# A change to a kernel

A Trainium2 kernel in raw Bass. Each change is traced through the code before it is run; then its result is given, and at the end why.

## The inputs

From the reference program:

~~~python
D_MODEL = 1024
BATCH = 1
SEQ = 512
DEPTH = 1
HEAD_DIM = 64
N_HEADS_A = 8
N_KV_A = 2
GROUP_A = N_HEADS_A // N_KV_A
N_HEADS_B = 8
WINDOW = 128
WIN_BLOCK = 128
T5_BUCKETS = 32
T5_MAX_DIST = 128
GRID_W = 64
NA_ROWS = 8
NA_COLS = 16
PEER_HEADS = 8
PEER_KEYS = 128
N_EXPERTS = PEER_KEYS * PEER_KEYS
PEER_QDIM = 256
PEER_HALF = PEER_QDIM // 2
PEER_TOPK = 16
PEER_CHUNK = 128
EPS = 1e-6
NEG = -1e30
W_QA = N_HEADS_A * HEAD_DIM
W_KVA = N_KV_A * HEAD_DIM
W_B = N_HEADS_B * HEAD_DIM
D_MIX = W_QA + W_B
D_IN = W_QA + 2 * W_KVA + 3 * W_B
IN_SPLITS = [W_QA, W_QA + W_KVA, W_QA + 2 * W_KVA, W_QA + 2 * W_KVA + W_B, W_QA + 2 * W_KVA + 2 * W_B]
A_Q_HEADS = 8
A_KV_HEADS = 2
A_GROUP = A_Q_HEADS // A_KV_HEADS
B_HEADS = 4
B_V_DIM = 2 * HEAD_DIM
A_Q = A_Q_HEADS * HEAD_DIM
A_KV = A_KV_HEADS * HEAD_DIM
B_QK = B_HEADS * 2 * HEAD_DIM
B_V = B_HEADS * B_V_DIM
MIX_WIDTH = A_Q + B_V
IN_WIDTH = A_Q + 2 * A_KV + 2 * B_QK + B_V
D_FF = 4 * D_MODEL
ROPE_THETA = 10000.0
def setup_inputs(seed=0):
    out = dict(first_inputs(seed))
    for name, value in second_inputs(seed + 1).items():
        if name != "x":
            out[name + "_2"] = value
    return out
def setup_inputs(seed=0):
    import zlib
    import numpy as np
    out = dict(_drawn_inputs(seed))
    spreads = {}
    factors = {'norm1_g': 4.501,
     'sink_a': 8.0,
     'out_norm_a': 4.168,
     'out_norm_b': 4.125,
     'a_q_norm_g_2': 8.0,
     'a_k_norm_g_2': 8.0,
     'b_q_norm_g_2': 5.29,
     'b_k_norm_g_2': 7.051,
     'lambda_q1_2': 5.926,
     'lambda_k1_2': 4.593,
     'lambda_q2_2': 4.564,
     'lambda_k2_2': 8.0}
    for name, (base, spread) in spreads.items():
        noise = np.random.default_rng([zlib.crc32(name.encode()), seed]).standard_normal(out[name].shape)
        drawn = base * np.exp(spread * noise) if base else spread * noise
        out[name] = __import__('jax').numpy.asarray(drawn.astype(out[name].dtype))
    for name, factor in factors.items():
        out[name] = (out[name] * factor).astype(out[name].dtype)
    return out
~~~

## The kernel

This version passes the check below. Parts that the changes do not touch are left out, as marked.

~~~python
from contextlib import ExitStack
import numpy as np
import concourse.bass as bass
from concourse import mybir
F32 = mybir.dt.float32
U32 = mybir.dt.uint32
BF16 = mybir.dt.bfloat16
F32R = mybir.dt.float32r
ALU = mybir.AluOpType
ACT = mybir.ActivationFunctionType
AX = mybir.AxisListType
D = 1024
S = 512
NT = 4
KB = 256
EPS = 1e-6
NEG = -1e30
LOW = -3.0e38
RING = 6
D_FF = 4096
LAMBDA_INIT = 0.8 - 0.6 * 1.0
class Lane:
    def __init__(self, sem, eng, serial=False):
        self.sem = sem
        self.eng = eng
        self.serial = serial
        self.count = 0
        self.waited = {}
    def wait(self, *tokens):
        for token in tokens:
            if token is None:
                continue
            if isinstance(token, list):
                self.wait(*token)
                continue
            sem, value = token
            if self.waited.get(sem.name, 0) < value:
                self.waited[sem.name] = value
                if self.eng is not None:
                    self.eng.wait_ge(sem, value)
    def do(self, fn, *waits, apart=False):
        self.wait(*waits)
        if self.serial and self.count and not apart:
            self.wait((self.sem, self.count))
        self.count += 1
        if self.eng is not None:
            fn(self.eng).then_inc(self.sem, 1)
        return (self.sem, self.count)
    def quiet(self, fn, *waits):
        self.wait(*waits)
        if self.eng is not None:
            fn(self.eng)
class Landing:
    def __init__(self, sem):
        self.sem = sem
        self.count = 0
    def load(self, lane, out, in_, *waits):
        lane.wait(*waits)
        self.count += 16
        if lane.eng is not None:
            lane.eng.dma_start(out, in_).then_inc(self.sem, 16)
        return (self.sem, self.count)
    def gather(self, lane, out, table, idx, *waits):
        lane.wait(*waits)
        self.count += 16
        if lane.eng is not None:
            lane.eng.indirect_dma_start(out, None, table, bass.IndirectOffsetOnAxis(ap=idx, axis=0)).then_inc(self.sem, 16)
        return (self.sem, self.count)
class Bank:
    def __init__(self, t):
        self.t = t
        self.drained = []
        self.held = False
N_DMA_SEMS = 64
PARTS = [(kb, 16) for kb in (36, 52, 92, 180)] + [(kb, 8) for kb in (60, 68, 76, 84, 92, 100, 108, 116, 124, 164, 172, 180, 188)]
def block_program(nc, a, out):
    with ExitStack() as ctx:
        sems = {n: ctx.enter_context(nc.semaphore(n)) for n in ("pe", "act", "dve", "pool")}
        dma_sems = [ctx.enter_context(nc.semaphore(f"dma{n}")) for n in range(N_DMA_SEMS)]
        parts = {}
        for kb, size in PARTS:
            with nc.sbuf_tensor(f"before{kb}_{size}", [128, kb * KB], F32):
                with nc.sbuf_tensor(f"part{kb}_{size}", [128, size * KB], F32R) as t:
                    parts[kb, size] = t[:, :]
        arena_t = ctx.enter_context(nc.sbuf_tensor("arena", [128, 196 * KB], F32))
        smalls_t = ctx.enter_context(nc.sbuf_tensor("smalls", [128, 8 * KB + 128], F32))
        uint_t = ctx.enter_context(nc.sbuf_tensor("uint", [128, 768], U32))
        psum = [ctx.enter_context(nc.psum_tensor(f"bank{n}", [128, 512], F32)) for n in range(8)]
        mem = (sems, dma_sems, arena_t[:, :], parts, smalls_t[:, :], uint_t[:, :], psum)
        block = ctx.enter_context(nc.Block())
        @block.sync
        def _(e):
            plan(a, out, mem, "sp", e)
        @block.scalar
        def _(e):
            plan(a, out, mem, "act", e)
        @block.vector
        def _(e):
            plan(a, out, mem, "dve", e)
        @block.gpsimd
        def _(e):
            plan(a, out, mem, "pool", e)
        @block.tensor
        def _(e):
            plan(a, out, mem, "pe", e)
def plan(a, out, mem, live, eng):
# ... lines 107 to 111 left out
    sp = Lane(None, eng if live == "sp" else None)
    names = [0]
    def landing():
        names[0] += 1
        return Landing(dma_sems[names[0] - 1])
    def at(kb, words):
        lo = int(kb * KB)
        return arena[:, lo:lo + words]
    banks = [Bank(t) for t in psum]
    turn = [0]
    def bank(among=(2, 3, 4, 5, 6, 7)):
        while True:
            turn[0] += 1
            b = banks[among[turn[0] % len(among)]]
            if not b.held:
                return b
    def hold():
        b = bank()
        b.held = True
        return b
    def release(b, t):
        b.held = False
        b.drained = [t]
    x = at(0, 4096).rearrange("p (i d) -> p i d", i=NT)
    slot = [at(16 + 4 * n, 1024) for n in range(5)]
    w_raw = [at(36 + 8 * n, 2048) for n in range(3)]
    ada_w = [at(108 + 8 * n, 2048).rearrange("p (k n) -> p k n", k=8) for n in range(8)]
    qz = at(124, 16 * 512).rearrange("p (m z t) -> p m z t", m=8, z=2)
    kT = at(156, 5 * 512).rearrange("p (m t) -> p m t", m=5)
    v1 = at(166, 4 * 640).rearrange("p (i n) -> p i n", i=NT)
    hT = [parts[kb, 16].rearrange("p (k t) -> p k t", k=8) for kb in (92, 180)]
# ... lines 143 to 145 left out
    keysT = [at(84, 1024), at(104, 1024)]
    o = at(180, 4096).rearrange("p (i d) -> p i d", i=NT)
    prob = [at(108 + 2 * n, 512) for n in range(4)]
    probT = [at(116 + 2 * n, 512).rearrange("p (k q) -> p k q", k=4) for n in range(3)]
# ... lines 150 to 159 left out
    used = [0]
    def small(words):
        lo = used[0]
        used[0] += words
        assert used[0] <= 8 * KB + 128
        return smalls[:, lo:lo + words]
    ident = small(128)
    eps = small(1)
    one = small(128)
    brow = [at(176 + n, 256) if n < 4 else at(24 + n, 256) for n in range(8)]
    c_col = small(8)
    c_tmp = small(8)
    sink = small(8)
    gain_o = small(8)
    stats = small(64)
    mx = small(64).rearrange("p (i h) -> p i h", i=NT)
    nm = small(64).rearrange("p (i h) -> p i h", i=NT)
    rs = small(64).rearrange("p (i h) -> p i h", i=NT)
    iota = small(16)
    gate_w = [small(128) for _ in range(2)]
    z = small(128)
    zg = small(128)
    diag = [at(16 + 0.5 * n, 128) for n in range(3)]
    top_i = uint[:, 0:256]
    top_c = uint[:, 256:384]
    tmp_u = uint[:, 384:512]
    idx = [uint[:, 512:640], uint[:, 640:768]]
    l_const = landing()
    l_x = [landing() for _ in range(NT)]
    l_c = landing()
    t_c = l_c.load(sp, c_col, a["c"])
    t_x = [l_x[i].load(sp, x[:, i, :], a["x"][128 * i:128 * i + 128, :]) for i in range(NT)]
    l_g1 = landing()
    t_g1 = l_g1.load(sp, slot[0], a["norm1_g"].partition_broadcast(128))
    l_const.load(act, ident, a["ident"])
    l_const.load(act, iota, a["iota"].partition_broadcast(128))
    l_const.load(act, sink, a["sink"].partition_broadcast(128))
    t_const = l_const.load(act, gain_o, a["gain_o"])
    t_ones = [dve.do(lambda e: e.memset(one, 1.0)), dve.do(lambda e: e.memset(eps, EPS))]
    t = act.do(lambda e: e.activation(c_tmp, c_col, ACT.Exp, scale=-1.0), t_c)
    t = dve.do(lambda e: e.tensor_scalar(c_tmp, c_tmp, 1.0, None, ALU.add), t, t_c)
    t = dve.do(lambda e: e.reciprocal(c_tmp, c_tmp), t)
    t_cs = dve.do(lambda e: e.tensor_tensor(c_tmp, c_tmp, c_col, ALU.mult), t)
    l_ada = [landing() for _ in range(8)]
    l_brow = [landing() for _ in range(8)]
    l_win = [landing() for _ in range(3)]
    ada_read = [None] * 8
    landed = {}
    def ada_place(n):
        return n if n < 8 else n % 2
    def load_ada(n):
        s = ada_place(n)
        cols = slice(256 * n, 256 * n + 256)
        tw = l_ada[s].load(sp, ada_w[s], a["w_ada"][:, cols].rearrange("(k p) n -> p k n", p=128), ada_read[s])
        tb = l_brow[s].load(sp, brow[s][0:1, :], a["b_ada"][:, cols], ada_read[s])
        landed[n] = [tw, tb]
    ada_sum = [at(32 + n, 256) for n in range(2)]
    sum_read = [None, None]
    summed = {}
    def ada_columns(n):
        s, v = ada_place(n), ada_sum[n % 2]
        t = dve.do(lambda e: e.tensor_scalar(v, ada_w[s][:, 0, :], c_tmp[:, 0:1], None, ALU.mult), landed[n], t_cs, sum_read[n % 2])
        for k in range(1, 8):
            t = dve.do(lambda e: e.scalar_tensor_tensor(v, ada_w[s][:, k, :], c_tmp[:, k:k + 1], v, ALU.mult, ALU.add), t)
        ada_read[s] = summed[n] = dve.do(lambda e: e.tensor_tensor(v[0:1, :], v[0:1, :], brow[s][0:1, :], ALU.add), t)
    def ada_total(n):
        b = bank()
        sum_read[n % 2] = pe.do(lambda e: e.matmul(b.t[:, 0:256], one, ada_sum[n % 2], start=True, stop=True),
                                summed[n], t_ones, b.drained)
        return b, sum_read[n % 2]
    def shift_chunk(n, dst, free):
        b, t = ada_total(n)
        b.drained = [act.do(lambda e: e.activation(dst, b.t[:, 0:256], ACT.Copy), t, free)]
        return b.drained[0]
    def scale_chunk(n, gain, free):
        b, t = ada_total(n)
        b.drained = [dve.do(lambda e: e.scalar_tensor_tensor(gain, b.t[:, 0:256], 1.0, gain, ALU.add, ALU.mult), t, free)]
        return b.drained[0]
    H = [slice(0, 512), slice(512, 1024)]
    Q = [slice(256 * n, 256 * n + 256) for n in range(4)]
    for n in range(8):
        load_ada(n)
    win_v = a["w_in"].rearrange("(k p) n -> p k n", p=128)
    raw_read = [None] * 3
    win_land = {}
    def load_win(c):
        if c < 9:
            win_land[c] = l_win[c % 3].load(sp, w_raw[c % 3].rearrange("p (k n) -> p k n", k=8),
                                            win_v[:, :, 256 * c:256 * c + 256], raw_read[c % 3])
    for c in range(3):
        load_win(c)
    t_ada = []
    for n in range(9):
        if n < 8:
            ada_columns(n)
        if n > 0:
            t_ada.append(shift_chunk(n - 1, slot[1][:, Q[n - 1]], None) if n < 5 else scale_chunk(n - 1, slot[0][:, Q[n - 5]], t_g1))
    ada_first = list(ada_read)
    load_ada(8)
    load_ada(9)
    def inverse_rms(ss, width, *waits):
        t = act.do(lambda e: e.activation(ss, ss, ACT.Sqrt, bias=eps, scale=1.0 / width), t_ones, *waits)
        return dve.do(lambda e: e.reciprocal(ss, ss), t)
    def inverse_rms_steps(ss, width, *waits):
        t = act.do(lambda e: e.activation(ss, ss, ACT.Sqrt, bias=eps, scale=1.0 / width), t_ones, *waits)
        yield
        return dve.do(lambda e: e.reciprocal(ss, ss), t)
    def sum_squares(src, scratch, dst, *waits):
        return act.do(lambda e: e.activation(scratch, src, ACT.Square, accum_out=dst), *waits)
    ss1 = stats[:, 0:4]
    for i in range(NT):
        t = sum_squares(x[:, i, :], slot[2], ss1[:, i:i + 1], t_x[i])
    t_r1 = inverse_rms(ss1, D, t)
    def transpose_blocks(src, n, copy_to, waits, lanes):
        done = []
        for f in range(0, n, 4):
            b = bank()
            m = min(4, n - f)
            for q in range(m):
                fn = lambda e, q=q: e.transpose(b.t[:, 128 * q:128 * q + 128], src[:, 128 * (f + q):128 * (f + q) + 128], ident)
                if q < m - 1:
                    pe.quiet(fn, waits, t_const, b.drained)
                else:
                    t = pe.do(fn, waits, t_const, b.drained)
            view = b.t[:, 0:128 * m].rearrange("p (k q) -> p k q", k=m)
            b.drained = [copy_to(f, m, view, t, lanes[(f // 4) % len(lanes)])]
            done += b.drained
        return done
    def copy(lane, dst, src, *waits):
        if lane is act:
            return act.do(lambda e: e.activation(dst, src, ACT.Copy), *waits)
        return dve.do(lambda e: e.tensor_copy(dst, src), *waits)
    def split(hi, lo, src, *waits, lane=dve):
        t = act.do(lambda e: e.activation(hi, src, ACT.Copy), *waits)
        return lane.do(lambda e: e.tensor_tensor(lo, src, hi.bitcast(F32), ALU.subtract), t, *waits)
    def product(out_ap, lhs, rhs, first, last_, waits, tell=False):
        pe.quiet(lambda e: e.matmul(out_ap, lhs[0], rhs[0], start=first, stop=False), waits)
        pe.quiet(lambda e: e.matmul(out_ap, lhs[0], rhs[1], start=False, stop=False))
        fn = lambda e: e.matmul(out_ap, lhs[1], rhs[0], start=False, stop=last_)
        if last_ or tell:
            return pe.do(fn)
        pe.quiet(fn)
    hn = [slot[2], at(172, 1024)]
    t_hn_read = [None, None]
    t_hT = []
    for i in range(NT):
        dst = hn[i % 2]
        t = dve.do(lambda e, i=i, dst=dst: e.scalar_tensor_tensor(dst, x[:, i, :], ss1[:, i:i + 1], slot[0], ALU.mult, ALU.mult),
                   t_r1, t_ada, t_x[i], t_hn_read[i % 2])
        t = dve.do(lambda e, dst=dst: e.tensor_tensor(dst, dst, slot[1], ALU.add), t)
        t_norm1 = t
        cols = slice(128 * i, 128 * i + 128)
        tt = transpose_blocks(dst, 8, lambda f, m, view, t, lane: split(
            hT[0][:, f:f + m, cols], hT[1][:, f:f + m, cols], view, t), [t], [act])
        t_hn_read[i % 2] = (pe.sem, pe.count)
        t_hT += tt
    t_zero = [pool.do(lambda e: e.memset(qz[64:128, :, 0, :], 0.0), ada_first), pool.do(lambda e: e.memset(qz[0:64, :, 1, :], 0.0))]
    l_g2 = landing()
    t_g2 = l_g2.load(sp, slot[0], a["norm2_g"].partition_broadcast(128), t_norm1)
    targets = [(slot[2], t_hn_read), (slot[1], t_norm1), (slot[0], t_g2), (slot[3], ada_first)]
    t_mod = [[], [], [], []]
    rest = list(range(8, 24))
    def begin_ada():
        if rest:
            n = rest[0]
            ada_columns(n)
            if n + 2 < 24:
                load_ada(n + 2)
    def end_ada():
        if rest:
            n = rest.pop(0)
            which = (n - 8) // 4
            dst, free = targets[which]
            fn = scale_chunk if which == 2 else shift_chunk
            t_mod[which].append(fn(n, dst[:, Q[n % 4]], free))
    t_q, t_k = [None] * 8, [None] * 5
    w_hi = [parts[60 + 8 * n, 8] for n in range(2)]
    w_lo = [parts[76 + 8 * n, 8] for n in range(2)]
    t_win, win_read = {}, [None] * 2
    def split_win(c):
        if c < 9:
            t_win[c] = raw_read[c % 3] = split(w_hi[c % 2], w_lo[c % 2], w_raw[c % 3], win_land[c], win_read[c % 2], lane=pool)
            load_win(c + 3)
    split_win(0)
    for c in range(9):
        split_win(c + 1)
        wv = [w[c % 2].rearrange("p (k n) -> p k n", k=8) for w in (w_hi, w_lo)]
        for m in (2 * c, 2 * c + 1):
            begin_ada()
            if m < 13:
                b = bank()
                for k in range(8):
                    t = product(b.t[:, :], [w[:, k, 128 * (m % 2):128 * (m % 2) + 128] for w in wv], [h[:, k, :] for h in hT],
                                k == 0, k == 7, [t_win[c], t_hT, b.drained])
                if m < 4 or 5 <= m < 9:
                    n = m if m < 4 else m - 1
                    act.do(lambda e: e.activation(qz[0:64, n, 0, :], b.t[0:64, :], ACT.Copy, scale=0.125), t, t_zero, ada_first)
                    t_q[n] = act.do(lambda e: e.activation(qz[64:128, n, 1, :], b.t[64:128, :], ACT.Copy, scale=0.125))
                    b.drained = [t_q[n]]
                else:
                    n = 0 if m == 4 else m - 8
                    t_k[n] = copy(dve, kT[:, n, :], b.t[:, :], t, t_hn_read, ada_first)
                    b.drained = [t_k[n]]
            else:
                lo, wd, tiles = (128, 128, range(NT)) if m == 13 else (0, 256, (0, 1) if m % 2 == 0 else (2, 3))
                dst = 0 if m == 13 else 128 + 256 * (c - 7)
                for i in tiles:
                    b = bank()
                    for k in range(8):
                        t = product(b.t[:, 0:wd], [h[:, k, 128 * i:128 * i + 128] for h in hT], [w[:, k, lo:lo + wd] for w in wv],
                                    k == 0, k == 7, [t_win[c], t_hT, b.drained])
                    t_v = copy(act, v1[:, i, dst:dst + wd], b.t[:, 0:wd], t, t_hn_read, ada_first)
                    b.drained = [t_v]
            end_ada()
        win_read[c % 2] = (pe.sem, pe.count)
    t_proj = (pe.sem, pe.count)
    assert not rest
    t_ada_read = ada_read + sum_read
    t_gate1, t_shift2, t_scale2, t_gate2 = t_mod
    l_wout, l_ba, l_keys = landing(), landing(), landing()
    t_ba = l_ba.load(sp, bias_a, a["bias_a"].rearrange("h p j -> p h j"), t_proj)
    t_wout = l_wout.load(act, w_out, a["w_out"].rearrange("(k p) n -> p k n", p=128), t_proj)
    l_bb = [landing() for _ in range(4)]
    bb_read = [None] * 4
    n_prob, n_probT = 4, 3
# ... lines 385 to 387 left out
    t_o = {}
    units = [(i, g, h) for i in range(NT) for g in (0, 1) for h in range(8)]
    def att_scores(u):
        i, g, h = units[u]
        lo, hi = (max(0, i - 1), min(NT - 1, i + 1)) if g == 0 else (0, NT - 1)
        nk = hi - lo + 1
        if g == 0:
            m, km, par = h % 4, 0, h // 4
            j0 = 128 * (lo - i + 1)
            bias, landed_b = bias_a[:, h, j0:j0 + 128 * nk], t_ba
        else:
            m, km, par = 4 + h // 2, 1 + h // 2, h % 2
            s = h % 4
            landed_b = l_bb[s].load(sp, bias_b[s], a["bias_b"][h, 128 * i:128 * i + 128, :], bb_read[s], t_proj)
            bias = bias_b[s]
        b = bank()
        t = pe.do(lambda e: e.matmul(b.t[:, 0:128 * nk], qz[:, m, par, 128 * i:128 * i + 128],
                                     kT[:, km, 128 * lo:128 * hi + 128], start=True, stop=True),
                  t_q[m], t_k[km], t_zero, b.drained)
        P = prob[u % n_prob][:, 0:128 * nk]
        c = 8 * g + h
        first = sink[:, h:h + 1] if g == 0 else LOW
        t = dve.do(lambda e: e.tensor_tensor_reduce(out=P, in0=b.t[:, 0:128 * nk], in1=bias, scale=1.0, scalar=first,
                                                    op0=ALU.add, op1=ALU.max, accum_out=mx[:, i, c:c + 1]),
                   t, landed_b, t_const, prob_read[u % n_prob])
        b.drained = [t]
        if g == 1:
            bb_read[s] = t
        t = dve.do(lambda e: e.tensor_scalar(nm[:, i, c:c + 1], mx[:, i, c:c + 1], -1.0, None, ALU.mult), t)
        return act.do(lambda e: e.activation(P, P, ACT.Exp, bias=nm[:, i, c:c + 1], accum_out=rs[:, i, c:c + 1]), t)
    def att_transpose(u, t):
        i, g, h = units[u]
        nk = (min(NT - 1, i + 1) - max(0, i - 1) + 1) if g == 0 else NT
        PT = probT[u % n_probT]
        tt = transpose_blocks(prob[u % n_prob], nk, lambda f, m, view, t, lane: copy(
            lane, PT[:, 0:m, :], view, t, probT_read[u % n_probT]), [t], [act if u % 2 else dve])
        prob_read[u % n_prob] = (pe.sem, pe.count)
        return tt
    def att_values(u, t):
        i, g, h = units[u]
        lo, hi = (max(0, i - 1), min(NT - 1, i + 1)) if g == 0 else (0, NT - 1)
        nk = hi - lo + 1
        if h == 0:
# ... lines 431 to 433 left out
        PT = probT[u % n_probT]
# ... lines 435 to 460 left out
    def sums(i):
        for g in (0, 1):
            t = sum_squares(o[:, i, 512 * g:512 * g + 512], junk[:, 0:512], ss_o[:, i, g:g + 1], t_o[i, g], t_proj)
        return t
    def mix(i, t_ro):
        for g in (0, 1):
            part = o[:, i, 512 * g:512 * g + 512]
            t = act.do(lambda e: e.activation(part, part, ACT.Copy, scale=ss_o[:, i, g:g + 1]), t_ro)
        mT = mixT[i % 2]
        def scaled(f, m, view, t, lane):
            gain = gain_o[:, f:f + m].unsqueeze(2).to_broadcast([128, m, 128])
            return dve.do(lambda e: e.tensor_tensor(mT[:, f:f + m, :], view, gain, ALU.mult), t, mixT_read[i % 2], t_const)
        mixed[i] = transpose_blocks(o[:, i, :], 8, scaled, [t], [dve]), (pe.sem, pe.count)
# ... lines 474 to 497 left out
    def outputs(tiles, t_ro):
        for i in tiles:
            if i not in mixed:
                mix(i, t_ro)
                yield
            if i + 1 in tiles:
                mix(i + 1, t_ro)
                yield
            yield from project_out(i)
    def inverse_rms_end(steps):
        try:
            next(steps)
        except StopIteration as end:
            return end.value
    prob_done, trans_done = {}, {}
    n_u = len(units)
# ... lines 514 to 529 left out
    t_att = (pe.sem, pe.count)
    l_wq = [landing() for _ in range(4)]
    wq_v = a["w_query"].rearrange("(k p) n -> p k n", p=128)
    t_wq = [l_wq[n].load(sp, w_q[:, :, 512 * n:512 * n + 512], wq_v[:, :, 512 * n:512 * n + 512], t_att) for n in range(4)]
    t_keys = [l_keys.load(sp, keysT[n], a["keysT"][:, 1024 * n:1024 * n + 1024], t_att, bb_read) for n in (0, 1)][-1]
    for _ in first_out:
        pass
    t_ro = inverse_rms_end(t_ro)
    other_out = outputs([2, 3], t_ro)
    h2T = at(172, 1024).rearrange("p (k q) -> p k q", k=8)
    top_v = small(256).rearrange("p (h b k) -> p h b k", h=8, b=2)
    top_f = small(256).rearrange("p (h b k) -> p h b k", h=8, b=2)
    top_s = small(128).rearrange("p (h k) -> p h k", h=8)
    ci_f = small(128)
    e_f = [small(128), small(128)]
    red = small(8)
    ti_v = top_i.rearrange("p (h b k) -> p h b k", h=8, b=2)
    tc_v = top_c.rearrange("p (h k) -> p h k", h=8)
    last = {"h2T": None, "score": None, "gate": [None, None]}
    ready = {}
    def top16(heads, t):
        t = [t] * len(heads)
        def each(fn):
            for n, head in enumerate(heads):
                t[n] = dve.do(lambda e: fn(e, *head), t[n], apart=n > 0)
        each(lambda e, src, v, ix: e.max(v[:, 0:8], src))
        yield
# ... lines 557 to 564 left out
    def choose(i, gathered):
        tt = transpose_blocks(h2[:, i, :], 8, lambda f, m, view, t, lane: copy(
            lane, h2T[:, f:f + m, :], view, t, last["h2T"], t_att), [t_h2[i]], [act])
        yield
        qT_read = [last["score"], last["score"]]
        t_best = []
        def best(n, t):
            for h in (2 * n, 2 * n + 1):
                for t_b in top16([(score[:, 256 * h + 128 * half:256 * h + 128 * half + 128], top_v[:, h, half, :],
                                   ti_v[:, h, half, :]) for half in (0, 1)], t):
                    yield
                t = t_b
            t_best.append(t)
# ... lines 578 to 701 left out
    def after_gather(i, t_acc, z_last):
        t2 = slot[1]
        for half in (0, 1):
            t = dve.do(lambda e, half=half: e.tensor_tensor(t2[:, H[half]], acc[half].t[:, :], slot[3][:, H[half]], ALU.mult), t_acc, t_gate2, last.get("t2"))
            acc[half].drained = [t]
        t = dve.do(lambda e: e.tensor_tensor(x[:, i, :], x[:, i, :], t2, ALU.add), t)
        yield
        ssf = stats[:, 16 + i:17 + i]
        ssa = stats[:, 20 + i:21 + i]
        t = sum_squares(x[:, i, :], t2, ssf, t)
        t = inverse_rms(ssf, D, t)
        t = dve.do(lambda e: e.scalar_tensor_tensor(x[:, i, :], x[:, i, :], ssf, slot[2], ALU.mult, ALU.mult), t, t_fg)
        yield
        t = sum_squares(x[:, i, :], t2, ssa, t)
        t = inverse_rms(ssa, D, t)
        t = last["gains"] = dve.do(lambda e: e.scalar_tensor_tensor(t2, x[:, i, :], ssa, slot[4], ALU.mult, ALU.mult), t, t_ag)
        yield
        t_hT2[i] = transpose_blocks(t2, 8, lambda f, m, view, t, lane: copy(
            lane, hT2[i][:, f:f + m, :], view, t, z_last), [t], [act])
        last["t2"] = (pe.sem, pe.count)
        yield
    def chain(*gens):
        for g in gens:
            yield from g
# ... lines 726 to 760 left out
    for i in range(NT):
        work = []
        if i > 0:
            work.append(after_gather(i - 1, t_acc, last["z"]))
        if i == 0:
            work += [rest_of_0, choose(1, None)]
        elif i < 3:
            work.append(choose(i + 1, last["idx_read"]))
        else:
            work += [project2(0), project2(1), project2(2)]
        t_acc = gather_tile(i, chain(*work))
        if i == 2:
            t_chosen = [t for pair in ready[3] for t in pair] + [last["h2T"]]
            w2_v = a["w_in_2"].rearrange("(k p) n -> p k n", p=128)
            t_win2 = [l_win2.load(sp, w_in2[k], w2_v[:, k, :], t_chosen) for k in range(8)][-1]
    qz2 = at(36, 16 * 512).rearrange("p (m z t) -> p m z t", m=8, z=2)
    kT2 = at(88, 5 * 512).rearrange("p (m t) -> p m t", m=5)
    sq = slot[4]
    gain = at(24, 1664)
    rope = at(100.5, 512).rearrange("p (i c d) -> p i c d", i=NT, c=2)
    rot = [at(186.5 + 2.5 * n, 640) for n in range(2)]
    lam_v = top_v.rearrange("p h b k -> p (h b k)")
    subln = e_f[0]
    l_b2 = landing()
    t_ring = [t_acc, last["z"]]
    t_projected = (pe.sem, pe.count)
    l_b2.load(sp, lam_v, a["lam"].partition_broadcast(128), t_chosen)
    l_b2.load(sp, subln, a["subln"].partition_broadcast(128), t_chosen)
    l_b2.load(sp, rope, a["rope"].rearrange("i p c d -> p i c d"), t_ring)
    t_zero2 = [pool.do(lambda e: e.memset(qz2[64:128, :, 0, :], 0.0), t_ring),
               pool.do(lambda e: e.memset(qz2[0:64, :, 1, :], 0.0), t_ring)]
    for _ in after_gather(3, t_acc, last["z"]):
        pass
    t_gathered = [t_acc, last["z"], last["t2"], t_chosen]
    t_b2 = l_b2.load(sp, gain, a["gain_qk"].partition_broadcast(128), last["gains"])
    lam = stats[:, 24:26]
    rr = small(26)
    t_qk2 = []
    t_rope = {}
    def head_norms(i):
        qk = rqk[i]
        qk3 = qk.rearrange("p (h d) -> p h d", d=64)
        for lo, hi in ((0, 16), (16, 26)):
            part = sq[:, 0:64 * (hi - lo)]
            t = act.do(lambda e: e.activation(part, qk[:, 64 * lo:64 * hi], ACT.Square), t_raw[i], last["gains"], (dve.sem, dve.count))
            yield
            t = dve.do(lambda e: e.tensor_reduce(rr[:, lo:hi], part.rearrange("p (h d) -> p h d", d=64), AX.X, ALU.add), t)
            yield
        t = inverse_rms(rr, 64, t)
        t = dve.do(lambda e: e.tensor_scalar(rr[:, 0:16], rr[:, 0:16], 0.125, None, ALU.mult), t)
        yield
        t = dve.do(lambda e: e.tensor_tensor(qk3, qk3, rr.unsqueeze(2).to_broadcast([128, 26, 64]), ALU.mult), t, t_raw[i])
        yield
        t = dve.do(lambda e: e.tensor_tensor(qk, qk, gain, ALU.mult), t, t_b2)
# ... lines 815 to 817 left out
        rb = rot[1].rearrange("p (h d) -> p h d", d=64)
        cos = rope[:, i, 0, :].unsqueeze(1).to_broadcast([128, 10, 64])
        t1 = dve.do(lambda e: e.tensor_tensor(ra, qa, cos, ALU.mult), t, t_projected)
        yield
        for part in range(4):
            d0, d1 = 16 * part, 16 * (part ^ 1)
            sin = rope[:, i, 1, d0:d0 + 16].unsqueeze(1).to_broadcast([128, 10, 16])
            t2 = dve.do(lambda e: e.tensor_tensor(rb[:, :, d0:d0 + 16], qa[:, :, d1:d1 + 16], sin, ALU.mult), t)
        t_rope[i] = dve.do(lambda e: e.tensor_tensor(qk[:, 512:1152], rot[0], rot[1], ALU.add), t1, t2)
        yield
    def place_heads(i):
        def place(f, m, view, t, lane):
            cols = slice(128 * i, 128 * i + 128)
            if f < 8:
                t1 = act.do(lambda e: e.activation(qz2[0:64, f:f + m, 0, cols], view[0:64], ACT.Copy), t, t_zero2)
                t2 = dve.do(lambda e: e.tensor_copy(qz2[64:128, f:f + m, 1, cols], view[64:128]), t, t_zero2)
                return [t1, t2]
            return copy(lane, kT2[:, f - 8:f - 8 + m, cols], view, t, t_ring)
        t_qk2.extend(transpose_blocks(rqk[i], 13, place, [t_rope[i]], [act, dve]))
    t_raw_free = t_gathered
    behind = chain(*[head_norms(i) for i in range(3)])
    for n, _ in enumerate(project2(3)):
        if n % 3 < 2:
            next(behind, None)
    t_proj2 = (pe.sem, pe.count)
# ... lines 843 to 846 left out
    for n in (0, 1):
        t = dve.do(lambda e, n=n: e.tensor_tensor_reduce(
            out=sq[:, 0:64], in0=lam_v[:, 128 * n:128 * n + 64], in1=lam_v[:, 128 * n + 64:128 * n + 128], scale=1.0, scalar=0.0,
            op0=ALU.mult, op1=ALU.add, accum_out=lam[:, n:n + 1]), t_b2)
    t = act.do(lambda e: e.activation(lam, lam, ACT.Exp), t)
    t = dve.do(lambda e: e.tensor_tensor(lam[:, 0:1], lam[:, 1:2], lam[:, 0:1], ALU.subtract), t)
    t_lam = dve.do(lambda e: e.tensor_scalar(lam[:, 0:1], lam[:, 0:1], -LAMBDA_INIT, None, ALU.add), t)
    neg_lam = lam[:, 0:1]
    for i in range(NT):
        place_heads(i)
    t_rot = (pe.sem, pe.count)
    w_out2 = at(108, 8192).rearrange("p (k n) -> p k n", k=8)
    bias2 = at(140, 4 * 896).rearrange("p (h j) -> p h j", h=4)
    l_wo2, l_bias2 = landing(), landing()
    t_bias2 = l_bias2.load(sp, bias2, a["bias_2"].rearrange("h p j -> p h j"), t_proj2)
    t_wo2 = l_wo2.load(sp, w_out2, a["w_out_2"].rearrange("(k p) n -> p k n", p=128), t_proj2)
    t_mg = l_mg.load(sp, slot[2], a["mlp_norm_g"].partition_broadcast(128), t_rot)
    o2 = at(180, 4096).rearrange("p (i d) -> p i d", i=NT)
    prob = [at(kb, 512) for kb in (154, 156, 158, 160, 176, 178)]
    probT = [at(162 + 2 * n, 512).rearrange("p (k q) -> p k q", k=4) for n in range(3)]
    mixT2 = [at(168 + 4 * n, 1024).rearrange("p (k q) -> p k q", k=8) for n in range(2)]
    prob_read = [t_proj2] * 6
    probT_read = [[t_proj2, t]] * 3
    units2 = [(i, g, h) for i in range(NT) for g in (0, 1) for h in range(8 if g == 0 else 4)]
    p_turn = [0]
    o2_bank = {}
    t_o2 = {}
    def scores2(u):
        i, g, h = units2[u]
        out_p = []
        for c in ((0,) if g == 0 else (0, 1)):
            s = p_turn[0] % 6
            p_turn[0] += 1
            P = prob[s]
            b = bank()
            if g == 0:
                m, km, par, col = 4 + h % 4, 0, h // 4, h
            else:
                m, km, par, col = h, 1 + h, c, 8 + 2 * h + c
            t = pe.do(lambda e: e.matmul(b.t[:, :], qz2[:, m, par, 128 * i:128 * i + 128], kT2[:, km, :], start=True, stop=True),
                      t_qk2, t_zero2, b.drained)
            m_c, n_c, r_c = mx[:, i, col:col + 1], nm[:, i, col:col + 1], rs[:, i, col:col + 1]
            if g == 0:
                t = dve.do(lambda e, b=b, m_c=m_c: e.tensor_reduce(m_c, b.t[:, :], AX.X, ALU.max), t)
                src = b.t[:, :]
            else:
                bias = bias2[:, h, 384 - 128 * i:896 - 128 * i]
                t = dve.do(lambda e, b=b, P=P, bias=bias, m_c=m_c: e.tensor_tensor_reduce(
                    out=P, in0=b.t[:, :], in1=bias, scale=1.0, scalar=LOW, op0=ALU.add, op1=ALU.max, accum_out=m_c), t, t_bias2, prob_read[s])
                b.drained = [t]
                src = P
            t = dve.do(lambda e, m_c=m_c, n_c=n_c: e.tensor_scalar(n_c, m_c, -1.0, None, ALU.mult), t)
            t = act.do(lambda e, P=P, src=src, n_c=n_c, r_c=r_c: e.activation(P, src, ACT.Exp, bias=n_c, accum_out=r_c), t, prob_read[s])
            if g == 0:
                b.drained = [t]
            out_p.append((s, r_c, t))
        if g == 1:
            (s0, r0, t0), (s1, r1, t1) = out_p
            t = dve.do(lambda e: e.reciprocal(r0, r0), t0)
            tq = dve.do(lambda e: e.reciprocal(r1, r1), t1)
            tq = dve.do(lambda e: e.tensor_scalar(r1, r1, neg_lam, None, ALU.mult), tq, t_lam)
            t = dve.do(lambda e: e.tensor_scalar(prob[s0], prob[s0], r0, None, ALU.mult), t)
            t = dve.do(lambda e: e.scalar_tensor_tensor(prob[s0], prob[s1], r1, prob[s0], ALU.mult, ALU.add), t, tq)
            prob_read[s1] = t
            return s0, t
        return out_p[0][0], out_p[0][2]
    def transpose2(u, st):
        s, t = st
        PT = probT[u % 3]
        tt = transpose_blocks(prob[s], 4, lambda f, m, view, t, lane: copy(
            lane, PT, view, t, probT_read[u % 3]), [t], [act if u % 2 else dve])
        prob_read[s] = (pe.sem, pe.count)
        return tt
    def values2(u, t, t_exp):
        i, g, h = units2[u]
        b = banks[g]
        wd = 64 if g == 0 else 128
        c0 = 64 * (h // 4) if g == 0 else 128 + 128 * h
        PT = probT[u % 3]
# ... lines 926 to 946 left out
    hn = [slot[1], slot[3], slot[4], slot[0]]
# ... lines 948 to 1009 left out
    def load_mlp(c):
        if c >= len(plan_mlp):
            return
        kind, half, n = plan_mlp[c]
        if kind == "up":
            dst, src = mlp_raw[c % 3].rearrange("p (k n) -> p k n", k=8), up_v[:, :, 256 * n:256 * n + 256]
        else:
            dst, src = mlp_raw[c % 3].rearrange("p (f n) -> p f n", f=4), down_v[:, 4 * n:4 * n + 4, H[half]]
        mlp_land[c] = l_mlp[c % 3].load(sp, dst, src, mlp_read[c % 3])
# ... lines 1019 to 1025 left out
    def turn3(i):
        cols = slice(128 * i, 128 * i + 128)
        t_hT3.extend(transpose_blocks(hn[i], 8, lambda f, m, view, t, lane: split(
            hT3[0][:, f:f + m, cols], hT3[1][:, f:f + m, cols], view, t, t_att2), [h3[i]], [act]))
    def split_chunk(c):
        t_split[c] = split(w_hi[c % 2], w_lo[c % 2], mlp_raw[c % 3], mlp_land[c], part_read[c % 2], t_rot)
        mlp_read[c % 3] = t_split[c]
        load_mlp(c + 3)
# ... lines 1034 to 1047 left out
    for g in (0, 1):
# ... lines 1049 to 1066 left out
        for half in (0, 1):
# ... lines 1068 to 1080 left out
            for i in range(NT):
# ... lines 1082 to 1084 left out
                if g == 1:
                    t_end = l_out.load(sp, out[128 * i:128 * i + 128, H[half]], x[:, i, H[half]], t)
    sp.wait(t_end)
def _bucket(rel):
    import math
    n = np.abs(rel)
    big = 8 + (np.log(np.maximum(n, 1).astype(np.float32) / np.float32(8)) / np.float32(math.log(16)) * np.float32(8)).astype(np.int32)
    return np.where(rel > 0, 16, 0) + np.where(n < 8, n, np.minimum(big, 15))
def _rope():
    half = 32
    t = np.arange(S)
    freq = (1.0 / (10000.0 ** (np.arange(0, half, 2, dtype=np.float32) / np.float32(half)))).astype(np.float32)
    ar = (t // 64).astype(np.float32)[:, None] * freq[None, :]
    ac = (t % 64).astype(np.float32)[:, None] * freq[None, :]
    cos = np.concatenate([np.cos(ar), np.cos(ar), np.cos(ac), np.cos(ac)], axis=1)
    sin = np.concatenate([-np.sin(ar), np.sin(ar), -np.sin(ac), np.sin(ac)], axis=1)
    return np.stack([cos, sin], axis=1).astype(np.float32).reshape(4, 128, 2, 64)
_PAIR = [64 * h + d for b in range(4) for h in (b, b + 4) for d in range(64)]
def _layout(i):
# ... lines 1104 to 1134 left out
    r["gain_qk"] = np.concatenate([np.tile(f[n][0], m) for n, m in (
# ... lines 1136 to 1142 left out
def kernel(**inputs):
    import concourse.bacc as _bacc
    from concourse.bass_utils import run_bass_kernel_spmd as _run
    nc = _bacc.Bacc("TRN2", target_bir_lowering=False, num_devices=1)
    arrays = _layout(inputs)
    aps = {n: nc.dram_tensor(f"in_{n}", v.shape, F32, kind="ExternalInput").ap() for n, v in arrays.items()}
    out = nc.dram_tensor("out_y", (S, D), F32, kind="ExternalOutput").ap()
    block_program(nc, aps, out)
    r = _run(nc, [{f"in_{n}": v for n, v in arrays.items()}], core_ids=[0])
    return r.results[0]["out_y"].reshape(1, S, D)
~~~

## The check

Each version is built for the chip and then run in the instruction-level simulator with its race detector on. The run must end, and the outputs must be finite and agree with the reference within bounds. A version can fail by a data race, a semaphore race, a deadlock, NaN or inf, wrong values, a read of memory that it has not written, or a refusal by the build. The simulator fills memory that was never written with NaN and refuses most reads of bytes that still belong to an earlier tile.

## Change 1, to the kernel above

~~~diff
--- before.py
+++ after.py
@@ -72,6 +72,8 @@
         self.drained = []
         self.held = False
 N_DMA_SEMS = 64
+POOL_FIRST = (1, 4, 6)
+POOL_REST = (10, 11, 12, 13, 14, 15)
 PARTS = [(kb, 16) for kb in (36, 52, 92, 180)] + [(kb, 8) for kb in (60, 68, 76, 84, 92, 100, 108, 116, 124, 164, 172, 180, 188)]
 def block_program(nc, a, out):
     with ExitStack() as ctx:
@@ -169,6 +171,7 @@
     brow = [at(176 + n, 256) if n < 4 else at(24 + n, 256) for n in range(8)]
     c_col = small(8)
     c_tmp = small(8)
+    half_q, half_1 = small(2), small(2)
     sink = small(8)
     gain_o = small(8)
     stats = small(64)
@@ -195,6 +198,11 @@
     l_const.load(act, iota, a["iota"].partition_broadcast(128))
     l_const.load(act, sink, a["sink"].partition_broadcast(128))
     t_const = l_const.load(act, gain_o, a["gain_o"])
+    t_half = []
+    for column, value in ((half_q, 0.125), (half_1, 1.0)):
+        for n in (0, 1):
+            t_half.append(dve.do(lambda e: e.memset(column[64 * n:64 * n + 64, n:n + 1], value)))
+            t_half.append(dve.do(lambda e: e.memset(column[64 * n:64 * n + 64, 1 - n:2 - n], 0.0)))
     t_ones = [dve.do(lambda e: e.memset(one, 1.0)), dve.do(lambda e: e.memset(eps, EPS))]
     t = act.do(lambda e: e.activation(c_tmp, c_col, ACT.Exp, scale=-1.0), t_c)
     t = dve.do(lambda e: e.tensor_scalar(c_tmp, c_tmp, 1.0, None, ALU.add), t, t_c)
@@ -206,7 +214,7 @@
     ada_read = [None] * 8
     landed = {}
     def ada_place(n):
-        return n if n < 8 else n % 2
+        return n % 8 if n < 16 else n % 2
     def load_ada(n):
         s = ada_place(n)
         cols = slice(256 * n, 256 * n + 256)
@@ -216,17 +224,23 @@
     ada_sum = [at(32 + n, 256) for n in range(2)]
     sum_read = [None, None]
     summed = {}
-    def ada_columns(n):
-        s, v = ada_place(n), ada_sum[n % 2]
-        t = dve.do(lambda e: e.tensor_scalar(v, ada_w[s][:, 0, :], c_tmp[:, 0:1], None, ALU.mult), landed[n], t_cs, sum_read[n % 2])
+    def ada_columns(n, lane=dve):
+        s = ada_place(n)
+        v = ada_w[s][:, 0, :] if n < 16 else ada_sum[n % 2]
+        free = None if n < 16 else sum_read[n % 2]
+        t = lane.do(lambda e: e.tensor_scalar(v, ada_w[s][:, 0, :], c_tmp[:, 0:1], None, ALU.mult), landed[n], t_cs, free)
         for k in range(1, 8):
-            t = dve.do(lambda e: e.scalar_tensor_tensor(v, ada_w[s][:, k, :], c_tmp[:, k:k + 1], v, ALU.mult, ALU.add), t)
-        ada_read[s] = summed[n] = dve.do(lambda e: e.tensor_tensor(v[0:1, :], v[0:1, :], brow[s][0:1, :], ALU.add), t)
+            t = lane.do(lambda e: e.scalar_tensor_tensor(v, ada_w[s][:, k, :], c_tmp[:, k:k + 1], v, ALU.mult, ALU.add), t)
+        ada_read[s] = summed[n] = lane.do(lambda e: e.tensor_tensor(v[0:1, :], v[0:1, :], brow[s][0:1, :], ALU.add), t)
     def ada_total(n):
         b = bank()
-        sum_read[n % 2] = pe.do(lambda e: e.matmul(b.t[:, 0:256], one, ada_sum[n % 2], start=True, stop=True),
-                                summed[n], t_ones, b.drained)
-        return b, sum_read[n % 2]
+        v = ada_w[ada_place(n)][:, 0, :] if n < 16 else ada_sum[n % 2]
+        t = pe.do(lambda e: e.matmul(b.t[:, 0:256], one, v, start=True, stop=True), summed[n], t_ones, b.drained)
+        if n < 16:
+            ada_read[ada_place(n)] = t
+        else:
+            sum_read[n % 2] = t
+        return b, t
     def shift_chunk(n, dst, free):
         b, t = ada_total(n)
         b.drained = [act.do(lambda e: e.activation(dst, b.t[:, 0:256], ACT.Copy), t, free)]
@@ -251,12 +265,10 @@
     t_ada = []
     for n in range(9):
         if n < 8:
-            ada_columns(n)
+            ada_columns(n, pool if n in POOL_FIRST else dve)
         if n > 0:
             t_ada.append(shift_chunk(n - 1, slot[1][:, Q[n - 1]], None) if n < 5 else scale_chunk(n - 1, slot[0][:, Q[n - 5]], t_g1))
-    ada_first = list(ada_read)
-    load_ada(8)
-    load_ada(9)
+            load_ada(n + 7)
     def inverse_rms(ss, width, *waits):
         t = act.do(lambda e: e.activation(ss, ss, ACT.Sqrt, bias=eps, scale=1.0 / width), t_ones, *waits)
         return dve.do(lambda e: e.reciprocal(ss, ss), t)
@@ -299,67 +311,80 @@
         if last_ or tell:
             return pe.do(fn)
         pe.quiet(fn)
-    hn = [slot[2], at(172, 1024)]
-    t_hn_read = [None, None]
-    t_hT = []
-    for i in range(NT):
-        dst = hn[i % 2]
-        t = dve.do(lambda e, i=i, dst=dst: e.scalar_tensor_tensor(dst, x[:, i, :], ss1[:, i:i + 1], slot[0], ALU.mult, ALU.mult),
-                   t_r1, t_ada, t_x[i], t_hn_read[i % 2])
-        t = dve.do(lambda e, dst=dst: e.tensor_tensor(dst, dst, slot[1], ALU.add), t)
-        t_norm1 = t
-        cols = slice(128 * i, 128 * i + 128)
-        tt = transpose_blocks(dst, 8, lambda f, m, view, t, lane: split(
-            hT[0][:, f:f + m, cols], hT[1][:, f:f + m, cols], view, t), [t], [act])
-        t_hn_read[i % 2] = (pe.sem, pe.count)
-        t_hT += tt
-    t_zero = [pool.do(lambda e: e.memset(qz[64:128, :, 0, :], 0.0), ada_first), pool.do(lambda e: e.memset(qz[0:64, :, 1, :], 0.0))]
-    l_g2 = landing()
-    t_g2 = l_g2.load(sp, slot[0], a["norm2_g"].partition_broadcast(128), t_norm1)
-    targets = [(slot[2], t_hn_read), (slot[1], t_norm1), (slot[0], t_g2), (slot[3], ada_first)]
-    t_mod = [[], [], [], []]
-    rest = list(range(8, 24))
-    def begin_ada():
-        if rest:
-            n = rest[0]
-            ada_columns(n)
-            if n + 2 < 24:
-                load_ada(n + 2)
-    def end_ada():
-        if rest:
-            n = rest.pop(0)
-            which = (n - 8) // 4
-            dst, free = targets[which]
-            fn = scale_chunk if which == 2 else shift_chunk
-            t_mod[which].append(fn(n, dst[:, Q[n % 4]], free))
-    t_q, t_k = [None] * 8, [None] * 5
     w_hi = [parts[60 + 8 * n, 8] for n in range(2)]
     w_lo = [parts[76 + 8 * n, 8] for n in range(2)]
     t_win, win_read = {}, [None] * 2
     def split_win(c):
         if c < 9:
             t_win[c] = raw_read[c % 3] = split(w_hi[c % 2], w_lo[c % 2], w_raw[c % 3], win_land[c], win_read[c % 2], lane=pool)
-            load_win(c + 3)
     split_win(0)
+    hn = [slot[2], at(172, 1024)]
+    t_hn_read = [None, None]
+    t_hT, t_hn = [], {}
+    for i in range(NT + 1):
+        if i < NT:
+            dst = hn[i % 2]
+            t = dve.do(lambda e: e.scalar_tensor_tensor(dst, x[:, i, :], ss1[:, i:i + 1], slot[0], ALU.mult, ALU.mult),
+                       t_r1, t_ada, t_x[i], t_hn_read[i % 2])
+            t_norm1 = t_hn[i] = dve.do(lambda e: e.tensor_tensor(dst, dst, slot[1], ALU.add), t)
+        if i > 0:
+            cols = slice(128 * i - 128, 128 * i)
+            t_hT += transpose_blocks(hn[(i - 1) % 2], 8, lambda f, m, view, t, lane: split(
+                hT[0][:, f:f + m, cols], hT[1][:, f:f + m, cols], view, t), [t_hn[i - 1]], [act])
+            t_hn_read[(i - 1) % 2] = (pe.sem, pe.count)
+    l_g2 = landing()
+    t_g2 = l_g2.load(sp, slot[0], a["norm2_g"].partition_broadcast(128), t_norm1)
+    t_mod = [[], [], [], []]
+    for n in POOL_REST:
+        ada_columns(n, pool)
+    split_win(1)
+    rest = [n for n in range(8, 24) if n not in POOL_REST]
+    def begin_ada():
+        if rest:
+            ada_columns(rest[0])
+    def end_ada(n=None):
+        if n is None:
+            if not rest:
+                return
+            n = rest.pop(0)
+        which = (n - 8) // 4
+        dst, free = ((slot[2], t_hn_read), (slot[1], t_norm1), (slot[0], t_g2), (slot[3], t_ada))[which]
+        fn = scale_chunk if which == 2 else shift_chunk
+        t_mod[which].append(fn(n, dst[:, Q[n % 4]], free))
+        following = n + 8 if n < 10 else n + 2 if n >= 16 else 24
+        if following < 24:
+            load_ada(following)
+    t_q, t_k = [None] * 8, [None] * 5
+    full = {}
+    def drain(m):
+        b, t = full.pop(m)
+        if m < 4 or 5 <= m < 9:
+            n = m if m < 4 else m - 1
+            act.do(lambda e: e.activation(qz[:, n, 0, :], b.t[:, :], ACT.Copy, scale=half_q[:, 0:1]), t, t_half, ada_read[2:8])
+            t_q[n] = act.do(lambda e: e.activation(qz[:, n, 1, :], b.t[:, :], ACT.Copy, scale=half_q[:, 1:2]))
+            release(b, t_q[n])
+        else:
+            n = 0 if m == 4 else m - 8
+            t_k[n] = copy(dve, kT[:, n, :], b.t[:, :], t, t_hn_read, ada_read[2:8])
+            release(b, t_k[n])
     for c in range(9):
-        split_win(c + 1)
+        if c > 0:
+            split_win(c + 1)
         wv = [w[c % 2].rearrange("p (k n) -> p k n", k=8) for w in (w_hi, w_lo)]
         for m in (2 * c, 2 * c + 1):
             begin_ada()
             if m < 13:
-                b = bank()
+                b = hold()
                 for k in range(8):
                     t = product(b.t[:, :], [w[:, k, 128 * (m % 2):128 * (m % 2) + 128] for w in wv], [h[:, k, :] for h in hT],
                                 k == 0, k == 7, [t_win[c], t_hT, b.drained])
-                if m < 4 or 5 <= m < 9:
-                    n = m if m < 4 else m - 1
-                    act.do(lambda e: e.activation(qz[0:64, n, 0, :], b.t[0:64, :], ACT.Copy, scale=0.125), t, t_zero, ada_first)
-                    t_q[n] = act.do(lambda e: e.activation(qz[64:128, n, 1, :], b.t[64:128, :], ACT.Copy, scale=0.125))
-                    b.drained = [t_q[n]]
-                else:
-                    n = 0 if m == 4 else m - 8
-                    t_k[n] = copy(dve, kT[:, n, :], b.t[:, :], t, t_hn_read, ada_first)
-                    b.drained = [t_k[n]]
+                full[m] = b, t
+                if m == 1:
+                    for n in POOL_REST:
+                        end_ada(n)
+                    drain(0)
+                if m > 0:
+                    drain(m)
             else:
                 lo, wd, tiles = (128, 128, range(NT)) if m == 13 else (0, 256, (0, 1) if m % 2 == 0 else (2, 3))
                 dst = 0 if m == 13 else 128 + 256 * (c - 7)
@@ -368,9 +393,11 @@
                     for k in range(8):
                         t = product(b.t[:, 0:wd], [h[:, k, 128 * i:128 * i + 128] for h in hT], [w[:, k, lo:lo + wd] for w in wv],
                                     k == 0, k == 7, [t_win[c], t_hT, b.drained])
-                    t_v = copy(act, v1[:, i, dst:dst + wd], b.t[:, 0:wd], t, t_hn_read, ada_first)
+                    t_v = copy(act, v1[:, i, dst:dst + wd], b.t[:, 0:wd], t, t_hn_read, ada_read[2:8])
                     b.drained = [t_v]
             end_ada()
+            if m % 2 == 0:
+                load_win(c + 3)
         win_read[c % 2] = (pe.sem, pe.count)
     t_proj = (pe.sem, pe.count)
     assert not rest
@@ -403,7 +430,7 @@
         b = bank()
         t = pe.do(lambda e: e.matmul(b.t[:, 0:128 * nk], qz[:, m, par, 128 * i:128 * i + 128],
                                      kT[:, km, 128 * lo:128 * hi + 128], start=True, stop=True),
-                  t_q[m], t_k[km], t_zero, b.drained)
+                  t_q[m], t_k[km], b.drained)
         P = prob[u % n_prob][:, 0:128 * nk]
         c = 8 * g + h
         first = sink[:, h:h + 1] if g == 0 else LOW
@@ -787,8 +814,6 @@
     l_b2.load(sp, lam_v, a["lam"].partition_broadcast(128), t_chosen)
     l_b2.load(sp, subln, a["subln"].partition_broadcast(128), t_chosen)
     l_b2.load(sp, rope, a["rope"].rearrange("i p c d -> p i c d"), t_ring)
-    t_zero2 = [pool.do(lambda e: e.memset(qz2[64:128, :, 0, :], 0.0), t_ring),
-               pool.do(lambda e: e.memset(qz2[0:64, :, 1, :], 0.0), t_ring)]
     for _ in after_gather(3, t_acc, last["z"]):
         pass
     t_gathered = [t_acc, last["z"], last["t2"], t_chosen]
@@ -829,8 +854,8 @@
         def place(f, m, view, t, lane):
             cols = slice(128 * i, 128 * i + 128)
             if f < 8:
-                t1 = act.do(lambda e: e.activation(qz2[0:64, f:f + m, 0, cols], view[0:64], ACT.Copy), t, t_zero2)
-                t2 = dve.do(lambda e: e.tensor_copy(qz2[64:128, f:f + m, 1, cols], view[64:128]), t, t_zero2)
+                t1 = act.do(lambda e: e.activation(qz2[:, f:f + m, 0, cols], view, ACT.Copy, scale=half_1[:, 0:1]), t, t_half, t_ring)
+                t2 = dve.do(lambda e: e.tensor_scalar(qz2[:, f:f + m, 1, cols], view, half_1[:, 1:2], None, ALU.mult), t, t_half, t_ring)
                 return [t1, t2]
             return copy(lane, kT2[:, f - 8:f - 8 + m, cols], view, t, t_ring)
         t_qk2.extend(transpose_blocks(rqk[i], 13, place, [t_rope[i]], [act, dve]))
@@ -884,7 +909,7 @@
             else:
                 m, km, par, col = h, 1 + h, c, 8 + 2 * h + c
             t = pe.do(lambda e: e.matmul(b.t[:, :], qz2[:, m, par, 128 * i:128 * i + 128], kT2[:, km, :], start=True, stop=True),
-                      t_qk2, t_zero2, b.drained)
+                      t_qk2, b.drained)
             m_c, n_c, r_c = mx[:, i, col:col + 1], nm[:, i, col:col + 1], rs[:, i, col:col + 1]
             if g == 0:
                 t = dve.do(lambda e, b=b, m_c=m_c: e.tensor_reduce(m_c, b.t[:, :], AX.X, ALU.max), t)
~~~

### Trace

1. The hunks in order.
   - Constants `POOL_FIRST` and `POOL_REST`.
   - `half_q`, `half_1`: four more words of `smalls`, filled by eight DVE memsets (`t_half`).
   - `ada_place`: eight slots for n < 16, then two.
   - `ada_columns` takes a lane, and for n < 16 sums in place in `ada_w[s][:, 0, :]`. `ada_total` frees slots with PE tokens.
   - First loop: chunks 1, 4, 6 go to Pool, and `load_ada(n + 7)` is issued inside.
   - `split_win(0)` moves up; the norm loop is skewed. Chunks 10 to 15 go to Pool; `t_zero` and `ada_first` are gone. q/k banks are held and drained by `drain`; q is written on all partitions with `half_q`.
   - `load_win(c + 3)` moves after the even m. The `t_zero` wait leaves `att_scores`.
   - The `t_zero2` memsets go; `place` writes all 128 partitions of `qz2` with `half_1`; `scores2` loses that wait.

2. Do the new columns fit and hold the right values? Before the change the printed `small` calls total 2131 words: 257 through `one`, 289 through `gain_o`, 545 through `rs`, 1073 through `zg`, 2105 through `red`, then 26. With the new 4 words the total is 2135, against 2176. Left-out lines might allocate more; the rest is not shown. Column 0 of `half_q` is 0.125 on rows 0-63 and 0 on rows 64-127; column 1 is the reverse. All four quarters are written. A pointer scale on a Copy already occurs in `mix`.

3. Are the ada slots reused safely? At n=1, `shift_chunk(0)` sets `ada_read[0]` to the PE matmul token, then `load_ada(8)` refills slot 0 after that token. At n=8, `load_ada(15)` refills slot 7 after total 7. The matmul waited on `summed`, so the reads of `brow[s]` are covered too. Then 8 leads to 16 in slot 0, 9 to 17 in slot 1, and 16 to 18 after `summed[16]`. `rest` is 8, 9, 16..23, ten entries consumed by m=0..9, so `assert not rest` holds. Each `landed[n]` exists before its use.

4. Is the in-place sum right? The first op scales `ada_w[s][:, 0, :]` onto itself; k=1..7 read other rows plus v, each waiting on the previous token. Row 0 then gains the bias, and the matmul with `one` sums the partitions. The Pool versions touch only SBUF. The Trainium skill warns about Pool cores reading partitions that another core wrote; each step here stays on its own partitions and waits besides. The skill names no rule against these opcodes on Pool.

5. Does a late bias row collide with `slot[3]`? `brow[4..7]` lie at 28 to 32 KiB, the same bytes as `slot[3]`, and are reloaded for 12..15. The first write of `slot[3]` is chunk 20, with free token `t_ada`, which is too old by itself. Its ACT instruction also waits on PE total 20, and PE earlier waited on `summed[12..15]` during m=1. Those Pool tokens follow the last `brow` reads. That ordering closes it.

6. Can q, k or v overwrite a live ada slot? `qz` is 124-156 KiB (slots 2-5), `kT` is 156-166 and `v1` is 166-176 (slots 6, 7 and `hn[1]`). `drain(0)` runs only after the six `end_ada(n)` calls at m=1, so `ada_read[2:8]` then holds the PE tokens of 10..15. `kT` and `v1` also wait on `t_hn_read`. Ordered for m=0, 1 and 17 alike.

7. Could the held banks or moved splits block? At most two banks among six are held at once, so `bank()` always finds one. Every token waited on belongs to an instruction emitted earlier in the plan, so no cycle forms. `load_win(3)` at c=0 waits on `raw_read[0]`, which is the split of chunk 0, and `split_win(3)` comes at c=2. `split_win(2)` waits on `win_read[0]` from the end of c=0.

8. Is the skewed norm loop sound? i=0 writes `hn[0]` and i=1 writes `hn[1]`, then transposes `hn[0]` and records its token. i=2 waits on that token before rewriting `hn[0]`. i=4 only transposes `hn[1]`. `t_norm1` is the add of i=3, so the norm2 load follows every read of `slot[0]`.

9. Do attention operands keep their initialisation? In `drain`, one ACT instruction writes z=0 and the next writes z=1, both over 128 partitions; `t_q[n]` is the later one on a strict FIFO engine. Zeros come from the scale. In these q drains ACT is the only reader of the bank.

10. Is `qz2` free when `place` writes it? The old memsets waited on `t_ring`; the new writes wait on the same list, later in the program, and both z halves become fully written before `t_qk2`. No byte is left unwritten.

11. Which PSUM accesses does `place` make? Before, ACT read `view[0:64]` and DVE read `view[64:128]`: different quadrants of one bank. Now `act.do(... activation(qz2[:, f:f + m, 0, cols], view, ...), t, t_half, t_ring)` and `dve.do(... tensor_scalar(qz2[:, f:f + m, 1, cols], view, half_1[:, 1:2], ...), t, t_half, t_ring)` both read all four quadrants of `b.t`. Does DVE wait for t1? No: its list holds only t, `t_half` and `t_ring`. ACT does not wait for t2 either.
    For i=0, f=0, both are released by the same PE token, each over 512 columns; f=4 does it again, and so does every tile up to i=3. The Trainium skill's PSUM page says ScalarE and VectorE reading one bank × quadrant together raises PSUM_COLLISION, reads against reads included, and colliding readers mostly get wrong data.

12. Does another line separate them? `b.drained` takes both tokens only for the next user of the bank. The destinations differ in z, so no data dependence orders them. ACT or DVE backlog may shift one start, but nothing enforces it. By contrast `split` makes its second engine wait on the ACT token, and `scores2` chains DVE to ACT. The pair in `place` stays unordered.

13. Weighing: slot recycling, held banks, half columns and removed zero fills all close on printed lines. What remains is the ACT/DVE pair on one PSUM bank in `place_heads`, unordered on every schedule and now sharing all quadrants. It is the first expected failure, as a bank conflict. The doubt is whether the detector reports two reads; if it does not, the values are right and the version should pass. The unseen `smalls` allocations add a small further doubt.

Verdict before the run: it fails with a data race (chance of passing: 42 in 100).

### Result

The version was refused by the build.

~~~text
ValueError: I-10522: Engine Pool is invalid for TensorScalarPtr instruction. Must be DVE. A scalar_tensor_tensor runs only on the Vector engine (DVE), and the compiler refuses the program. Use nc.vector.scalar_tensor_tensor
  line 268, in plan: ada_columns(n, pool if n in POOL_FIRST else dve)
  line 233, in ada_columns: t = lane.do(lambda e: e.scalar_tensor_tensor(v, ada_w[s][:, k, :], c_tmp[:, k:k + 1], v, ALU.mult, ALU.add), t)
  line 47, in do: fn(self.eng).then_inc(self.sem, 1)
  line 233, in <lambda>: t = lane.do(lambda e: e.scalar_tensor_tensor(v, ada_w[s][:, k, :], c_tmp[:, k:k + 1], v, ALU.mult, ALU.add), t)
~~~

## Trying a fix

The message refuses `scalar_tensor_tensor` on Pool: the instruction behind it must run on DVE. Change 1 gave `ada_columns` a `lane` and used `lane.do` for the k=1..7 step, so `pool` reaches it from `POOL_FIRST` (line 268 of the message) and would again from `POOL_REST`. Line 233 is the fused multiply-add; the `tensor_scalar` before it, also on Pool, was not refused. A repair must give Pool the same sum without the fused opcode. Scaling row k in place and adding it to `v` needs no space, since the slot is reloaded only after its total. Sending the chunks back to DVE would undo the change. The separate hazard of step 11 is mended too: DVE and ACT read one PSUM bank in `place`, so DVE should wait on `t1`.

~~~diff
--- before.py
+++ after.py
@@ -231,5 +231,10 @@
         t = lane.do(lambda e: e.tensor_scalar(v, ada_w[s][:, 0, :], c_tmp[:, 0:1], None, ALU.mult), landed[n], t_cs, free)
         for k in range(1, 8):
-            t = lane.do(lambda e: e.scalar_tensor_tensor(v, ada_w[s][:, k, :], c_tmp[:, k:k + 1], v, ALU.mult, ALU.add), t)
+            if lane is pool:
+                row = ada_w[s][:, k, :]
+                t = pool.do(lambda e: e.tensor_scalar(row, row, c_tmp[:, k:k + 1], None, ALU.mult), t)
+                t = pool.do(lambda e: e.tensor_tensor(v, v, row, ALU.add), t)
+            else:
+                t = lane.do(lambda e: e.scalar_tensor_tensor(v, ada_w[s][:, k, :], c_tmp[:, k:k + 1], v, ALU.mult, ALU.add), t)
         ada_read[s] = summed[n] = lane.do(lambda e: e.tensor_tensor(v[0:1, :], v[0:1, :], brow[s][0:1, :], ALU.add), t)
     def ada_total(n):
@@ -856,5 +861,5 @@
             if f < 8:
                 t1 = act.do(lambda e: e.activation(qz2[:, f:f + m, 0, cols], view, ACT.Copy, scale=half_1[:, 0:1]), t, t_half, t_ring)
-                t2 = dve.do(lambda e: e.tensor_scalar(qz2[:, f:f + m, 1, cols], view, half_1[:, 1:2], None, ALU.mult), t, t_half, t_ring)
+                t2 = dve.do(lambda e: e.tensor_scalar(qz2[:, f:f + m, 1, cols], view, half_1[:, 1:2], None, ALU.mult), t, t_half, t_ring, t1)
                 return [t1, t2]
             return copy(lane, kT2[:, f - 8:f - 8 + m, cols], view, t, t_ring)
~~~

Pool now issues only `tensor_scalar` and `tensor_tensor`. Each of the 14 new steps per chunk waits on the one before, on its own partitions, and `summed[n]` still follows all of them, so a reload cannot meet the new row writes. The wait on `t1` names an earlier ACT instruction and closes no cycle. The refusal hid the whole run: slot reuse, held banks and the left-out lines remain untested, and a pointer `tensor_scalar` on Pool could still be refused later. Chance of passing: 80 in 100.

The patched version passed the check.

The run confirms that Pool accepts the two-operation sum and that the values agree; the patched version was not run on a chip. This cures the fault for the check, and Pool keeps its chunks. It gives up the fused step and, in `place`, the overlap of ACT and DVE; no run tested the `t1` wait alone. "Pool now issues only" holds for `ada_columns`: printed `gather` can issue an indirect DMA on Pool.

## Why change 1 failed

The deciding rule is stated by the build message: the fused multiply-add has one legal engine, and the choice of lane cannot change that. Before the change `ada_columns` had no lane argument and issued every one of its steps through `dve.do`, which kept the operation legal.

On a chip. The build refuses this version, so no program exists and nothing reaches a chip.

The trace in hindsight. Step 4 went wrong. It closed on "names no rule against these opcodes on Pool", so an argument from silence stood in for a check of the engine. The printed kernel gave a warning: every `scalar_tensor_tensor` in it is issued through `dve`, while the printed Pool compute operations are `memset` and, in `split`, `tensor_tensor`. The step answered the new pairing of engine and operation only with SBUF access, core order and that argument. Step 13 repeats the error: it calls the ACT/DVE pair what remains and the first expected failure, and says that the version should pass if the detector ignores two reads, while the build refuses the Pool operation in either case. The verdict therefore named the wrong kind of failure.

Steps 11 and 12 describe a separate hazard that the refused build never reached. The PSUM page supports the conflict; whether the simulator would report it was not run. The patched version lacks it, because the second operation now also waits on `t1`. The recounts in steps 2, 3 and 7 hold.

To carry over. When a change passes a different lane to a helper, check every operation inside against the engines that may run it. A `scalar_tensor_tensor` belongs on the Vector engine only, even where `tensor_scalar` and `tensor_tensor` are accepted on Pool.
